# A change to a kernel

A Trainium2 kernel in raw Bass. Each change is traced through the code before it is run; then its result is given, and at the end why.

## The inputs

From the reference program:

~~~python
D_MODEL = 1024
BATCH = 1
SEQ = 512
DEPTH = 2
DEC_BATCH = 8
DEC_SEQ = 8
PAST_LEN = 1024
PAGE_SIZE = 128
N_A_LAYERS = (DEPTH + 1) // 2
N_C_LAYERS = DEPTH // 2
MIX_WIDTH = D_MODEL
S5_WIDTH = MIX_WIDTH // 2
S5_GROUP = 16
S5_GROUPS = S5_WIDTH // S5_GROUP
S5_STATE = 64
S5_DT_MIN = 0.001
S5_DT_MAX = 0.1
MOBA_HEADS = 8
MOBA_HEAD_DIM = (MIX_WIDTH - S5_WIDTH) // MOBA_HEADS
MOBA_BLOCK = 256
MOBA_TOPK = 3
MOBA_QCHUNK = 16
ROPE_THETA = 500000.0
ROPE_DIM = MOBA_HEAD_DIM // 4
HGRN_WIDTH = MIX_WIDTH // 2
HGRN_HEADS = 4
HGRN_HEAD_DIM = HGRN_WIDTH // HGRN_HEADS
HGRN_CHUNK = 64
SB_HEADS = 8
SB_HEAD_DIM = (MIX_WIDTH - HGRN_WIDTH) // SB_HEADS
SB_QBLOCK = 128
IN_A = S5_WIDTH + 3 * MOBA_HEADS * MOBA_HEAD_DIM
IN_C = 4 * HGRN_WIDTH + 3 * SB_HEADS * SB_HEAD_DIM
D_FF = 2816
CONV_W = 3
PLE_DIM = 256
POOL_NUM = 5
POOL_DEN = 4
EPS = 1e-6
NEG = -1e30
kernel_name = 'hybrid_s5_moba_hgrn2_stickbreak_step'
~~~

The reference program's inputs, by name, type and shape:

~~~text
x_prompt: float32 [1, 512, 1024]
x_sample: float32 [8, 8, 1024]
p_prompt: float32 [2, 1, 512, 256]
p_sample: float32 [2, 8, 8, 256]
cache_moba_k: float32 [1, 80, 128, 8, 64]
cache_moba_v: float32 [1, 80, 128, 8, 64]
state_s5_re: float32 [1, 8, 32, 64]
state_s5_im: float32 [1, 8, 32, 64]
state_hgrn: float32 [1, 8, 4, 128, 128]
cache_sb_k: float32 [1, 80, 128, 8, 64]
cache_sb_v: float32 [1, 80, 128, 8, 64]
state_ffn: float32 [2, 8, 2, 5632]
page_table: int32 [8, 8]
g_mix_pre: float32 [2, 1024]
g_mix_post: float32 [2, 1024]
g_ffn_pre: float32 [2, 1024]
g_ffn_post: float32 [2, 1024]
w_ffn_up: float32 [2, 1024, 5632]
w_ffn_conv: float32 [2, 3, 5632]
b_ffn_conv: float32 [2, 5632]
w_ffn_down: float32 [2, 2816, 1024]
w_ple_proj: float32 [2, 256, 1024]
w_ple_gate: float32 [2, 1024, 1024]
g_ple: float32 [2, 1024]
w_in_a: float32 [1, 1024, 2048]
w_out_a: float32 [1, 1024, 1024]
s5_a_re: float32 [1, 32, 64]
s5_a_im: float32 [1, 32, 64]
s5_log_dt: float32 [1, 32]
s5_b_re: float32 [1, 32, 64, 16]
s5_b_im: float32 [1, 32, 64, 16]
s5_c_re: float32 [1, 32, 16, 64]
s5_c_im: float32 [1, 32, 16, 64]
s5_d: float32 [1, 32, 16]
s5_w_glu: float32 [1, 512, 512]
s5_b_glu: float32 [1, 512]
w_in_c: float32 [1, 1024, 3584]
w_out_c: float32 [1, 1024, 1024]
hgrn_lb: float32 [2, 512]
g_hgrn_norm: float32 [1, 128]
~~~

## The kernel

This version passes the check below. Parts that the changes do not touch are left out, as marked.

~~~python
from contextlib import ExitStack
import concourse.bass as bass
import numpy as np
from concourse import mybir
F32 = mybir.dt.float32
F32R = mybir.dt.float32r
I32 = mybir.dt.int32
ALU = mybir.AluOpType
ACT = mybir.ActivationFunctionType
AXX = mybir.AxisListType.X
P = 128
D = 1024
KD = D // P
TP = 512
NB = 8
TS = 8
NS = NB * TS
T = TP + NS
# ... lines 19 to 21 left out
FT = DFF // P
PLE = 256
PAST = 1024
PAGE = 128
NPG = PAST // PAGE
NH = 8
HD = 64
# ... lines 29 to 36 left out
HH = 4
CL = 128
NCL = TP // CL
LEVELS = [64, 32, 16, 8, 4, 2, 1]
EPS = 1e-6
NEG = -1e30
ATT_SCALE = HD ** -0.5
# ... lines 44 to 47 left out
RAW = 4
# ... lines 49 to 59 left out
LCON = [{"cos": 0, "sin": T, "causal": 2 * T, "new": 2 * T + P},
        {"reset": 0, "level": T, "causal": T + 7 * 64, "new": T + 7 * 64 + P}]
NLCON = 2 * T + P + NB // 2 * NS
def build(nc, A):
    with ExitStack() as ctx:
        def sb(name, cols, dt=F32, parts=P):
            return ctx.enter_context(nc.sbuf_tensor("sb_" + name, [parts, cols], dt))
        def sem(name):
            return ctx.enter_context(nc.semaphore(name))
# ... lines 69 to 82 left out
        lcon = sb("lcon", NLCON)
        vec = sb("vec", DEPTH * NVEC)
        small = sb("small", 64)
        rstd = sb("rstd", T)
        pages = sb("pages", NB * NPG, I32, 1)
        arena = sb2("arena", 26300)
        psum = ctx.enter_context(nc.psum_tensor("psum", [P, 8, 512], F32))
        h = h_sb[:, :].rearrange("p (k t) -> p k t", k=KD)
        a = a_sb[:, :].rearrange("p (k t) -> p k t", k=KD)
        y = y_sb[:, :].rearrange("p (k t) -> p k t", k=KD)
# ... lines 93 to 99 stand in the diff
        eps_col = small[:, 0:1]
        one_col = small[:, 1:2]
# ... lines 102 to 105 left out
        def cut(at, n):
            return arena[:, at:at + n]
        def vcol(layer, name, k=0):
            c = layer * NVEC + VEC[name] + k
            return vec[:, c:c + 1]
        pe_stage, act_stage, dve_stage = sem("pe_stage"), sem("act_stage"), sem("dve_stage")
        x_in, con_in, lcon_in, pages_in = (sem(x) for x in ("x_in", "con_in", "lcon_in", "pages_in"))
        slab_in = [sem(f"slab_in{i}") for i in range(RING)]
        acc_ready = sem("acc_ready")
        raw_in = [sem(f"raw_in{i}") for i in range(RAW)]
        draw_in = [sem(f"draw_in{i}") for i in range(DRING)]
        wh_ready, wl_ready, xh_ready, xl_ready, part_done, h_new = (
            sem(x) for x in ("wh_ready", "wl_ready", "xh_ready", "xl_ready", "part_done", "h_new"))
        dve_step, act_step = sem("dve_step"), sem("act_step")
        sq_ready, rs_ready = sem("sq_ready"), sem("rs_ready")
        stored = sem("stored")
# ... lines 122 to 124 left out
            def do(self, ins):
                self.n += 1
                ins.then_inc(self.s, 1)
                self.eng.wait_ge(self.s, self.base + self.n)
# ... lines 129 to 134 left out
        class Engine:
# ... lines 136 to 141 left out
            def fence(self):
                self.eng.drain().then_inc(self.own, 1)
                self.stage += 1
                for s in (pe_stage, act_stage, dve_stage):
                    self.eng.wait_ge(s, self.stage)
        block = ctx.enter_context(nc.Block())
        _c = [0]
        def take(n):
            _c[0] += n
            return _c[0] - n
        zq_at = take(8 * T)
        zqk = cut(zq_at, 8 * T).rearrange("p (m t) -> p m t", m=8)
        vt = cut(take(4 * 512), 4 * 512).rearrange("p (i n) -> p i n", i=4)
        vs = cut(take(512), 512)
# ... lines 156 to 188 left out
        copied = {"act": sem("act_copied"), "dve": sem("dve_copied")}
# ... lines 190 to 197 left out
            def next(self, by="act"):
                s, held = self.n % 4, self.last[self.n % 4]
                self.n += 1
                self.count[by] += 1
                self.last[s] = (copied[by], self.count[by])
                return Tile(s, self.n, self.last[s], held)
# ... lines 204 to 253 left out
        def act_split_rhs(e, src, high, after=None):
# ... lines 255 to 266 left out
        def act_split_slab(e, n, used, off=0):
# ... lines 268 to 302 left out
        def act_norm(e, acc, src, sq, fresh=False):
# ... lines 304 to 316 left out
        def dve_norm(e, acc, src, dst, layer, gain, residual=False, ready=None):
# ... lines 318 to 341 left out
        (dt, adt, mag, mag8, kf, r, r2, sn, cs, nr, den, rden, crr, cii, u0, u1) = tiny[:16]
# ... lines 343 to 536 left out
        def pe_s5_states(e, acc):
# ... lines 538 to 560 left out
            for j in range(4):
                t = acc.next("act")
                wait_emptied(e, t)
                for g2 in range(2):
                    r0 = 64 * g2
# ... lines 566 to 641 left out
        def sp_s5_states(ld):
            ld.sp.wait_ge(mt_zero, 1)
            for j in range(4):
                ld.sp.wait_ge(kp_full, j + 1)
# ... lines 646 to 648 left out
        def pe_s5_out(e, acc):
# ... lines 650 to 653 left out
            for j in range(5):
                if j < 4:
                    t = acc.next("act")
                    wait_emptied(e, t)
                    for g2 in range(2):
                        r0 = 64 * g2
# ... lines 660 to 687 left out
        def act_s5_out(e, acc):
            for what, j, t in s5_out_tiles(acc):
# ... lines 690 to 695 left out
                else:
                    e.eng.activation(y[:, j, :].rearrange("p (c b s) -> p b s c", b=2, s=4),
                                     pair(t.s).rearrange("p b (s c) -> p b s c", s=4),
                                     ACT.Copy).then_inc(copied["act"], 1)
        def pe_glu(e, acc):
            for m in range(4):
# ... lines 702 to 705 left out
                mm_tile(e, pair(t.s), slabs[:, m // 2, 4 * (m % 2):4 * (m % 2) + 4], y, 4).then_inc(acc_ready, 1)
# ... lines 707 to 724 left out
        _c[0] = mixer_free
        kv_at = take(2 * NPG * 512)
        tmp_at = kv_at + 2 * NPG * 512
# ... lines 728 to 742 stand in the diff
                    r0, c, n = 64 * (hh % 2), hh // 2, P * (i + 1)
                    if u >= 2:
                        pe.wait_ge(prob_ready, u - 1)
                    pe.matmul(psum[:, u % 2, 0:n], zqk[r0:r0 + 64, c, i * P:(i + 1) * P], zqk[r0:r0 + 64, 4 + c, 0:n],
                              start=True, stop=True).then_inc(sco_ready, 1)
                if 1 <= u <= len(UNITS):
# ... lines 749 to 752 left out
                    for j in range(i + 1):
                        last = pe.transpose(psum[:, 2 + (u - 1) % 2, j * P:(j + 1) * P],
                                            pb[(u - 1) % 2][:, j * P:(j + 1) * P], ident)
                    last.then_inc(ptr_ready, 1)
                if u >= 2:
# ... lines 758 to 776 stand in the diff
                    n = P * (i + 1)
# ... lines 778 to 780 left out
                    act.activation(pb[u % 2][:, 0:n], psum[:, u % 2, 0:n], ACT.Exp, scale=ATT_SCALE,
                                   bias=stat[:, 2 + u % 2:3 + u % 2], accum_out=stat[:, 4 + u % 2:5 + u % 2])\
                       .then_inc(prob_ready, 1)
                if u >= 1:
# ... lines 785 to 788 left out
                    act.activation(ptb[(u - 1) % 2][:, 0:i + 1, :], psum[:, 2 + (u - 1) % 2, 0:P * (i + 1)]
# ... lines 790 to 798 stand in the diff
                    hh, i = UNITS[u]
# ... lines 800 to 808 left out
                if u >= 1:
                    w = u - 1
                    n = P * (UNITS[w][1] + 1)
                    v.wait_ge(prob_ready, w + 1)
# ... lines 813 to 965 stand in the diff
        ub = [cut(take(TU), TU) for _ in range(4)]
        cb = [cut(take(T), T) for _ in range(4)]
        fst = cut(take(2 * FT * NB * 2), 2 * FT * NB * 2).rearrange("p (m b j) -> p m b j", m=2 * FT, b=NB)
        fo_at = take(2 * FT * 18)
        fo = cut(fo_at, 2 * FT * 18).rearrange("p (m x) -> p m x", m=2 * FT)
        assert _c[0] <= 26300, _c[0]
        ptile = cut(0, 2 * T).rearrange("p (k t) -> p k t", k=2)
        fst_in, pt_in = sem("fst_in"), sem("pt_in")
        conv_a, conv_d, geg_ready, x_new = sem("conv_a"), sem("conv_d"), sem("geg_ready"), sem("x_new")
# ... lines 975 to 990 left out
        def sp_dense(ld, slot0, slabs_n, at, per=1):
# ... lines 992 to 1046 left out
        def act_up(e, acc):
# ... lines 1048 to 1053 left out
            def split_slab(i, n):
                act.wait_ge(raw_in[n % RAW], 16 * (raws[n % RAW] + 1 + n // RAW) + i * (16 * RING // RAW))
# ... lines 1056 to 1129 left out
        def sp_up(ld, n0):
            sp = ld.sp
# ... lines 1132 to 1160 left out
        def act_split_down(e, n, used=None):
# ... lines 1162 to 1278 left out
        _c[0] = mixer_free
        def heads(at, n=T):
# ... lines 1281 to 1284 left out
        s0_at = take(NB * HH * P)
        s0 = cut(s0_at, NB * HH * P).rearrange("p (b h v) -> p b h v", b=NB, h=HH)
        sp_state = cut(take(HH * P), HH * P).rearrange("p (h v) -> p h v", h=HH)
        att_at = take(HH * NCL * P)
# ... lines 1289 to 1361 left out
        def pe_hgrn(e):
# ... lines 1363 to 1371 left out
            for i, w in enumerate(LEVELS):
                pe.wait_ge(qk_ready, i + 1)
                b0 = 5 if i % 2 == 0 else 0
# ... lines 1375 to 1415 left out
            for hh in range(HH):
                b0 = 5 if hh % 2 == 0 else 0
# ... lines 1418 to 1432 left out
        def act_hgrn(e):
# ... lines 1434 to 1454 left out
            e.st.do(act.activation(ex.rearrange("p h (a n) -> p (h a) n", a=2), psum[:, :, 0:HALF], ACT.Ln,
                                   scale=1.0 / P, bias=eps_col))
            act.activation(ex, ex, ACT.Exp, scale=-0.5).then_inc(exa_ready, 1)
        def dve_hgrn(e):
# ... lines 1459 to 1462 left out
            for hh in range(HH):
                do(v.tensor_tensor_scan(out=bh[:, hh, :], data0=lcon[:, L["reset"]:L["reset"] + T], data1=bh[:, hh, :],
                                        initial=0.0, op0=ALU.mult, op1=ALU.add))
# ... lines 1466 to 1471 left out
            def add_level(i):
                w = LEVELS[i]
                b0 = 5 if i % 2 == 0 else 0
# ... lines 1475 to 1487 left out
            for i, w in enumerate(LEVELS):
                cols = T if w <= TS // 2 else TP
                def blocks(z):
# ... lines 1491 to 1494 left out
                tt(xx[:, :, :, 0:w], ref, bb[:, :, :, 0:w], ALU.subtract).then_inc(ex_ready, 1)
# ... lines 1496 to 1519 left out
            for c in range(NCL):
# ... lines 1521 to 1523 left out
                for hh in range(HH):
                    new = psum[:, 5 + c % 2, hh * P:(hh + 1) * P]
# ... lines 1526 to 1533 left out
            for hh in range(HH):
                b0 = 5 if hh % 2 == 0 else 0
                v.wait_ge(sk_mm, hh + 1)
                for b in range(NB):
                    at = TP + (b + 1) * TS - 1
                    last = v.scalar_tensor_tensor(s0[:, b, hh, :], s0[:, b, hh, :], ex[:, hh, at:at + 1],
                                                  psum[:, b0 + b // 4, (b % 4) * P:(b % 4 + 1) * P], ALU.mult, ALU.add)
                last.then_inc(sk_new, 1)
            v.wait_ge(exa_ready, len(LEVELS) + 2)
            g = vec[:, NVEC + VEC["g_hgrn"]:NVEC + VEC["g_hgrn"] + 1]
# ... lines 1544 to 1559 stand in the diff
                    r0, c, n = 64 * (hh % 2), hh // 2, TP - P * j
                    if u >= 2:
                        pe.wait_ge(zc_ready, u - 1)
                    pe.matmul(psum[:, u % 2, 0:n], zqk[r0:r0 + 64, 4 + c, j * P:(j + 1) * P], zqk[r0:r0 + 64, c, j * P:TP],
                              start=True, stop=True).then_inc(zs_ready, 1)
                if 1 <= u <= len(SBU):
# ... lines 1566 to 1572 left out
                    if j < 3:
                        pe.matmul(psum[:, 2 + b, P:n], tri, s_t[b][:, P:n], start=True, stop=False)
                        last = pe.matmul(psum[:, 2 + b, P:n], ones, r_t[b][:, P:n], start=False, stop=True)
                    last.then_inc(tt_ready, 1)
                if u >= 2:
# ... lines 1578 to 1593 stand in the diff
                    act.wait_ge(zs_ready, u + 1)
                    if u >= 2:
                        act.wait_ge(d_ready, u - 1)
                    act.activation(z_t[b][:, 0:n], psum[:, b, 0:n], ACT.Copy, scale=ATT_SCALE).then_inc(zc_ready, 1)
                if 1 <= u <= len(SBU):
# ... lines 1599 to 1601 left out
                    act.activation(e_t[b][:, 0:n], e_t[b][:, 0:n], ACT.Ln, bias=one_col).then_inc(l_ready, 1)
                if u >= 2:
                    n, b = TP - P * SBU[u - 2][1], u % 2
                    act.wait_ge(d_ready, u - 1)
# ... lines 1606 to 1617 stand in the diff
                    n, b = TP - P * SBU[u - 2][1], u % 2
                    v.wait_ge(tt_ready, u - 1)
                    if u >= 4:
                        v.wait_ge(ow_ready, u - 3)
                    tt(w_t[b][:, 0:n], z_t[b][:, 0:n], psum[:, 2 + b, 0:n], ALU.subtract).then_inc(d_ready, 1)
# ... lines 1623 to 1628 left out
                if 1 <= u <= len(SBU):
# ... lines 1630 to 1639 left out
                    if j:
                        r = r_t[1 - b]
# ... lines 1642 to 1681 stand in the diff
            sp.dma_start(h, A["x"].rearrange("(k p) t -> p k t", p=P)).then_inc(x_in, 16)
            sp.dma_start(con[:, :], A["con"]).then_inc(con_in, 16)
            sp.dma_start(vec[:, :], A["vec"]).then_inc(con_in, 16)
            sp.dma_start(small[:, :], A["small"]).then_inc(con_in, 16)
            sp.dma_start(lcon[:, :], A["lcon"][0]).then_inc(lcon_in, 16)
            for dst, name in S5_LOADS:
                sp.dma_start(dst, A[name]).then_inc(s5_in, 16)
# ... lines 1689 to 1696 left out
            sp.dma_start(pages[0:1, :], A["pages"]).then_inc(pages_in, 16)
            sp.wait_ge(pages_in, 16)
            for s in (pe_stage, act_stage, dve_stage):
                sp.wait_ge(s, 4)
# ... lines 1701 to 1713 stand in the diff
            sp.wait_ge(pe_stage, LAST)
            sp.wait_ge(act_stage, LAST)
            sp.wait_ge(dve_stage, LAST)
            stores = 0
            for dst, src in OUT:
                sp.dma_start(dst, src).then_inc(y_stored, 16)
                stores += 16
            sp.wait_ge(y_stored, stores)
        @block.gpsimd
        def _(eng):
            def ended(stage):
                for s in (pe_stage, act_stage, dve_stage):
                    eng.wait_ge(s, stage)
            def store(dst, src):
                eng.dma_start(dst, src).then_inc(stored, 16)
                eng_stores[0] += 16
            eng_stores = [0]
            ended(3)
            store(A["o_mk"], zqk[:, 4:8, :])
            store(A["o_mv"][0:TP].rearrange("(i p) n -> p i n", p=P), vt)
# ... lines 1734 to 1760 stand in the diff
        def _(eng):
            e, acc = Engine(eng, act_stage, act_step), Acc()
# ... lines 1763 to 1771 left out
            act_glu(e, acc)
# ... lines 1773 to 1780 stand in the diff
            act_proj_c(e, acc)
# ... lines 1782 to 1791 stand in the diff
        @block.vector
        def _(eng):
# ... lines 1794 to 1805 left out
            for _ in s5_out_tiles(acc):
                pass
            dve_glu(e, acc)
# ... lines 1809 to 1816 stand in the diff
            dve_proj_c(e, acc)
            e.fence()
# ... lines 1819 to 1828 stand in the diff
        @block.tensor
        def _(eng):
# ... lines 1831 to 1839 left out
            eng.wait_ge(copied["act"], acc.count["act"])
            pe_glu(e, acc)
# ... lines 1842 to 1849 stand in the diff
            e.fence()
# ... lines 1851 to 1858 stand in the diff
def tiles(v):
    return np.asarray(v).reshape(-1, P).T
def shape_constants():
# ... lines 1862 to 1871 left out
    lcon = np.zeros((2, P, NLCON), np.float32)
# ... lines 1873 to 1884 left out
    def new(ok):
# ... lines 1886 to 1904 left out
def lay_out(x):
    A = {}
# ... lines 1907 to 1941 left out
    rows, down = [], []
# ... lines 1943 to 1961 left out
def kernel(**inputs):
# ... lines 1963 to 1966 left out
    A = {n: nc.dram_tensor(n, v.shape, mybir.dt.from_np(v.dtype), kind="ExternalInput").ap() for n, v in arrays.items()}
    for n, shape in OUTS.items():
        A[n] = nc.dram_tensor(n, shape, F32, kind="ExternalOutput").ap()
    build(nc, A)
    r = run_bass_kernel_spmd(nc, [arrays], core_ids=[0]).results[0]
    def keys(v, n):
# ... lines 1973 to 1989 left out
~~~

## The check

Each version is built for the chip and then run in the instruction-level simulator with its race detector on. The run must end, and the outputs must be finite and agree with the reference within bounds. A version can fail by a data race, a semaphore race, a deadlock, NaN or inf, wrong values, a read of memory that it has not written, or a refusal by the build. The simulator fills memory that was never written with NaN and refuses most reads of bytes that still belong to an earlier tile.

## Change 1, to the kernel above

~~~diff
--- before.py
+++ after.py
@@ -93,7 +93,7 @@
         wx = arena[:, 26300 - 4 * SLAB:26300].rearrange("p (s k n) -> p s k n", s=4, k=KD)
         slabs = ring[:, :].rearrange("p (s k n) -> p s k n", s=RING, k=KD)
         dslabs = ring[:, 0:DRING * DSLAB].rearrange("p (s k n) -> p s k n", s=DRING, k=11)
-        split = [(slabs[:, 4 + 2 * i], slabs[:, 5 + 2 * i]) for i in range(2)] + [(wx[:, 2 * i], wx[:, 2 * i + 1]) for i in range(2)]
+        split = [(z[:, at + 2 * i], z[:, at + 1 + 2 * i]) for z, at in ((slabs, RAW), (wx, 0)) for i in range(2)]
         dsplit = [[z[:, at + i * DSLAB:at + (i + 1) * DSLAB].rearrange("p (k n) -> p k n", k=11) for i in range(2)]
                   for z, at in ((ring, DRING * DSLAB), (y_sb, 0))]
         ident, ones, rot, tri = (con[:, CON[x]:CON[x] + P] for x in ("ident", "ones", "rot", "tri"))
@@ -728,15 +728,132 @@
         kv = [z.rearrange("p (g n) -> p g n", g=NPG) for z in (
             cut(kv_at, NPG * 512), cut(kv_at + NPG * 512, NPG * 512),
             ring[:, RAW * SLAB:RING * SLAB], a_sb[:, 0:NPG * 512])]
-        assert _c[0] == tmp_at
-        pb = [cut(tmp_at + i * 512, 512) for i in range(2)]
-        ptb = [cut(tmp_at + (2 + i) * 512, 512).rearrange("p (j n) -> p j n", j=4) for i in range(2)]
+        NPAIR = NB // 2
+        KEYS = PAST + NS
+        _c[0] = tmp_at
+        qz_at = take(4 * NPAIR * 2 * 32)
+        qz_flat = cut(qz_at, 4 * NPAIR * 2 * 32)
+        qz = qz_flat.rearrange("p (c i s x) -> p c i s x", c=4, i=NPAIR, s=2)
+        wz = cut(take(KEYS), KEYS)
+        we = cut(take(KEYS), KEYS)
+        wt = cut(take(9 * P), 9 * P).rearrange("p (g n) -> p g n", g=9)
+        osb = cut(take(2 * P), 2 * P)
+        sst = cut(take(40), 40)
+        unit_at = _c[0]
+        s_new, s_newt, s_out = psum[:, 7, 0:NS], psum[0:NS, 7, NS:NS + P], psum[:, 7, NS + P:NS + 3 * P]
+        def between(pieces, u, last, due):
+            for x in range(u, 8 * NPAIR + 16) if u == last else [u]:
+                for i, p in enumerate(pieces):
+                    for d in due:
+                        if 8 * i + d == x:
+                            next(p, None)
+        kv_in = [sem(f"kv_in{i}") for i in range(4)]
+        queries, k_used, v_used, z_copied, bias_ready, sw_ready, wt_full, wt_ready, rden_ready, o_scaled, ot_full, y_copied = (
+            sem(x) for x in ("queries", "k_used", "v_used", "z_copied", "bias_ready", "sw_ready", "wt_full", "wt_ready",
+                             "rden_ready", "o_scaled", "ot_full", "y_copied"))
+        neg_ready, soft_ready, sub_ready = sem("neg_ready"), sem("soft_ready"), sem("sub_ready")
+        def sp_stream(eng, keys, values, layer):
+            def pair_of(i, n):
+                for s in range(2):
+                    ids = [eng.value_load(pages[0:1, bass.ds((2 * i + s) * NPG + g, 1)], min_val=0,
+                                          max_val=keys.shape[0] - 1) for g in range(NPG)]
+                    for cache, at, used in ((keys, s, k_used), (values, 2 + s, v_used)):
+                        if n is not None:
+                            eng.wait_ge(used, n + s)
+                        for g in range(NPG):
+                            src = cache[bass.ds(ids[g], 1)]
+                            src = src.rearrange("a p n -> p (a n)") if len(cache.shape) == 3 else \
+                                src.rearrange("a p c n -> p (a c n)")
+                            eng.dma_start(kv[at][:, g, :], src).then_inc(kv_in[at], 16)
+            pair_of(0, NB * layer - 1 if layer else None)
+            with eng.Fori(1, NPAIR) as i:
+                pair_of(i, NB * layer - 1 + 2 * i)
+        def pe_sample_pair(e, layer, i):
+            pe = e.eng
+            n = NPAIR * layer + i
+            if i == 0:
+                pe.wait_ge(queries, layer + 1)
+            for s in range(2):
+                for c in range(4):
+                    pe.matmul(s_new[32 * c:32 * c + 32], qz[:, c, i, s, :], zqk[:, 4 + c, TP:T],
+                              start=(s == 0), stop=(s == 1))
+            for s in range(2):
+                pe.wait_ge(kv_in[s], 16 * NPG * (n + 1))
+                keys = kv[s].rearrange("p g (c n) -> p g c n", c=4)
+                for half in range(2):
+                    for c in range(4):
+                        last = pe.matmul(psum[32 * c:32 * c + 32, 5 + half, :], qz[:, c, i, s, :],
+                                         keys[:, 4 * half:4 * half + 4, c, :], start=(s == 0), stop=(s == 1))
+                last.then_inc(k_used, 1)
+                yield
+            pe.wait_ge(sw_ready, n + 1)
+            for g in range(NPG):
+                pe.transpose(psum[:, 5 + g // 4, (g % 4) * P:(g % 4 + 1) * P], wz[:, g * P:(g + 1) * P], ident)
+            if n >= 1:
+                pe.wait_ge(y_copied, n)
+            pe.transpose(s_newt, wz[:, PAST:KEYS], ident).then_inc(wt_full, 1)
+            yield
+            pe.wait_ge(wt_ready, n + 1)
+            for s in range(2):
+                pe.wait_ge(kv_in[2 + s], 16 * NPG * (n + 1))
+                for g in range(NPG + 1):
+                    rows = P if g < NPG else NS
+                    v = kv[2 + s][:, g, :] if g < NPG else vs
+                    for c in range(4):
+                        last = pe.matmul(s_out[32 * c:32 * c + 32, s * P:(s + 1) * P],
+                                         wt[0:rows, g, 32 * c:32 * c + 32], v[0:rows, c * P:(c + 1) * P],
+                                         start=(g == 0), stop=(g == NPG))
+                last.then_inc(v_used, 1)
+                yield
+            pe.wait_ge(o_scaled, n + 1)
+            for s in range(2):
+                last = pe.transpose(s_out[:, s * P:(s + 1) * P], osb[:, s * P:(s + 1) * P], ident)
+            last.then_inc(ot_full, 1)
+            yield
+        def act_turned(e, n):
+            act = e.eng
+            act.wait_ge(wt_full, n + 1)
+            if n >= 1:
+                act.wait_ge(v_used, 2 * n)
+            act.activation(wt[:, 0:NPG, :].rearrange("p (a g) n -> p a (g n)", a=2), psum[:, 5:7, :], ACT.Copy)
+            act.activation(wt[0:NS, NPG, :], s_newt, ACT.Copy).then_inc(wt_ready, 1)
+        def dve_queries(e):
+            v = e.eng
+            e.st.do(v.memset(qz_flat, 0.0))
+            q = zqk[:, 0:4, TP:T].rearrange("p c (i s t) -> p c i s t", s=2, t=TS)
+            for s in range(2):
+                for g in range(2):
+                    at = 16 * s + 8 * g
+                    e.st.do(v.tensor_copy(qz[64 * g:64 * g + 64, :, :, s, at:at + TS], q[64 * g:64 * g + 64, :, :, s, :]))
+            v.drain().then_inc(queries, 1)
+        def dve_outputs(e, i, n, rden):
+            v = e.eng
+            v.wait_ge(v_used, 2 * n + 2)
+            if n >= 1:
+                v.wait_ge(ot_full, n)
+            if rden is None:
+                v.tensor_copy(osb, s_out).then_inc(o_scaled, 1)
+            else:
+                v.tensor_scalar(osb, s_out, rden, None, ALU.mult).then_inc(o_scaled, 1)
+            yield
+            v.wait_ge(ot_full, n + 1)
+            for s in range(2):
+                for g in range(2):
+                    at = TP + (2 * i + s) * TS
+                    o = s_out[64 * g:64 * g + 64, s * P:(s + 1) * P].rearrange("p (c x) -> p c x", c=4)
+                    last = v.tensor_copy(y[64 * g:64 * g + 64, 4:8, at:at + TS], o[:, :, 16 * s + 8 * g:16 * s + 8 * g + TS])
+            last.then_inc(y_copied, 1)
+            yield
+        pb = [cut(unit_at + i * 512, 512) for i in range(2)]
+        ptb = [cut(unit_at + (2 + i) * 512, 512).rearrange("p (j n) -> p j n", j=4) for i in range(2)]
         stat = small[:, 8:64]
         sco_ready, nmx_ready, prob_ready, pn_ready, ptr_ready, pt_ready, o_unit, o_copied = (
             sem(x) for x in ("sco_ready", "nmx_ready", "prob_ready", "pn_ready", "ptr_ready", "pt_ready", "o_unit", "o_copied"))
         UNITS = [(hh, i) for hh in range(NH) for i in range(4)]
+        DUE_A = {"pe": (4, 7, 9, 10, 11, 13), "act": (8, 9), "dve": (8, 12, 14)}
         def pe_moba_prompt(e):
             pe = e.eng
+            samples = [pe_sample_pair(e, 0, i) for i in range(NPAIR)]
             for u in range(len(UNITS) + 2):
                 if u < len(UNITS):
                     hh, i = UNITS[u]
@@ -758,19 +875,22 @@
                     hh, i = UNITS[u - 2]
                     r0, c = 64 * (hh % 2), hh // 2
                     pe.wait_ge(pt_ready, u - 1)
-                    if hh % 2 == 0 and i == 0 and c >= 2:
-                        pe.wait_ge(o_copied, c - 1)
+                    if hh % 2 == 0 and i == 0 and c >= 1:
+                        pe.wait_ge(o_copied, c)
                     for j in range(i + 1):
-                        last = pe.matmul(psum[r0:r0 + 64, 4 + c % 2, i * P:(i + 1) * P],
+                        last = pe.matmul(psum[r0:r0 + 64, 4, i * P:(i + 1) * P],
                                          vt[:, j, hh * HD:(hh + 1) * HD], ptb[u % 2][:, j, :],
                                          start=(j == 0), stop=(j == i))
                     last.then_inc(o_unit, 1)
+                between(samples, u, len(UNITS) + 1, DUE_A["pe"])
         def act_moba_prompt(e):
             act = e.eng
             def copy_out(c):
                 act.wait_ge(o_unit, 8 * (c + 1))
-                act.activation(y[:, 4 + c, 0:TP], psum[:, 4 + c % 2, :], ACT.Copy).then_inc(o_copied, 1)
+                act.activation(y[:, 4 + c, 0:TP], psum[:, 4, :], ACT.Copy).then_inc(o_copied, 1)
             act.wait_ge(stored, 16 * 5)
+            act.preload_act_table_set("natural_log_exp_and_others")
+            samples = [act_moba_sample(e, i) for i in range(NPAIR)]
             for u in range(len(UNITS) + 1):
                 if u < len(UNITS):
                     hh, i = UNITS[u]
@@ -790,9 +910,14 @@
                                    .rearrange("p (j n) -> p j n", j=i + 1), ACT.Copy).then_inc(pt_ready, 1)
                 if u >= 9 and (u - 9) % 8 == 0:
                     copy_out((u - 9) // 8)
-            copy_out(3)
+                if u == len(UNITS):
+                    copy_out(3)
+                between(samples, u, len(UNITS), DUE_A["act"])
         def dve_moba_prompt(e):
             v, do = e.eng, e.st.do
+            v.wait_ge(stored, 16 * 5)
+            dve_queries(e)
+            samples = [dve_moba_sample(e, i) for i in range(NPAIR)]
             causal = lcon[:, LCON[0]["causal"]:LCON[0]["causal"] + P]
             for u in range(len(UNITS) + 1):
                 if u < len(UNITS):
@@ -813,153 +938,48 @@
                     do(v.reciprocal(stat[:, 6 + w % 2:7 + w % 2], stat[:, 4 + w % 2:5 + w % 2]))
                     v.tensor_scalar(pb[w % 2][:, 0:n], pb[w % 2][:, 0:n], stat[:, 6 + w % 2:7 + w % 2], None, ALU.mult)\
                      .then_inc(pn_ready, 1)
-        NPAIR = NB // 2
-        KEYS = PAST + NS
-        _c[0] = tmp_at
-        qz_at = take(4 * NPAIR * 2 * 32)
-        qz_flat = cut(qz_at, 4 * NPAIR * 2 * 32)
-        qz = qz_flat.rearrange("p (c i s x) -> p c i s x", c=4, i=NPAIR, s=2)
-        wz = [cut(take(KEYS), KEYS) for _ in range(2)]
-        we = [cut(take(KEYS), KEYS) for _ in range(2)]
-        wt = [cut(take(9 * P), 9 * P).rearrange("p (g n) -> p g n", g=9) for _ in range(2)]
-        osb = cut(take(2 * P), 2 * P)
-        sst = [cut(take(40), 40) for _ in range(2)]
-        assert _c[0] <= 26300, _c[0]
-        kv_in = [sem(f"kv_in{i}") for i in range(4)]
-        queries, k_used, v_used, z_copied, bias_ready, sw_ready, wt_full, wt_ready, rden_ready, o_scaled, ot_full, y_copied = (
-            sem(x) for x in ("queries", "k_used", "v_used", "z_copied", "bias_ready", "sw_ready", "wt_full", "wt_ready",
-                             "rden_ready", "o_scaled", "ot_full", "y_copied"))
-        neg_ready, soft_ready, sub_ready = sem("neg_ready"), sem("soft_ready"), sem("sub_ready")
-        def sp_stream(eng, keys, values, layer):
-            def pair_of(i, n):
-                for s in range(2):
-                    ids = [eng.value_load(pages[0:1, bass.ds((2 * i + s) * NPG + g, 1)], min_val=0,
-                                          max_val=keys.shape[0] - 1) for g in range(NPG)]
-                    for cache, at, used in ((keys, s, k_used), (values, 2 + s, v_used)):
-                        if n is not None:
-                            eng.wait_ge(used, n + s)
-                        for g in range(NPG):
-                            src = cache[bass.ds(ids[g], 1)]
-                            src = src.rearrange("a p n -> p (a n)") if len(cache.shape) == 3 else \
-                                src.rearrange("a p c n -> p (a c n)")
-                            eng.dma_start(kv[at][:, g, :], src).then_inc(kv_in[at], 16)
-            pair_of(0, NB * layer - 1 if layer else None)
-            with eng.Fori(1, NPAIR) as i:
-                pair_of(i, NB * layer - 1 + 2 * i)
-        def pe_samples(e, layer):
-            pe = e.eng
-            pe.wait_ge(queries, layer + 1)
-            for i in range(NPAIR):
-                n = NPAIR * layer + i
-                b0 = 3 * (i % 2)
-                for s in range(2):
-                    for c in range(4):
-                        pe.matmul(psum[32 * c:32 * c + 32, b0 + 2, 0:NS], qz[:, c, i, s, :], zqk[:, 4 + c, TP:T],
-                                  start=(s == 0), stop=(s == 1))
-                for s in range(2):
-                    pe.wait_ge(kv_in[s], 16 * NPG * (n + 1))
-                    keys = kv[s].rearrange("p g (c n) -> p g c n", c=4)
-                    for half in range(2):
-                        for c in range(4):
-                            last = pe.matmul(psum[32 * c:32 * c + 32, b0 + half, :], qz[:, c, i, s, :],
-                                             keys[:, 4 * half:4 * half + 4, c, :], start=(s == 0), stop=(s == 1))
-                    last.then_inc(k_used, 1)
-                pe.wait_ge(sw_ready, n + 1)
-                for g in range(NPG):
-                    pe.transpose(psum[:, b0 + g // 4, (g % 4) * P:(g % 4 + 1) * P], wz[i % 2][:, g * P:(g + 1) * P], ident)
-                pe.transpose(psum[0:NS, b0 + 2, 0:P], wz[i % 2][:, PAST:KEYS], ident).then_inc(wt_full, 1)
-                pe.wait_ge(wt_ready, n + 1)
-                if n >= 1:
-                    pe.wait_ge(o_scaled, n)
-                for s in range(2):
-                    pe.wait_ge(kv_in[2 + s], 16 * NPG * (n + 1))
-                    for g in range(NPG + 1):
-                        rows = P if g < NPG else NS
-                        v = kv[2 + s][:, g, :] if g < NPG else vs
-                        for c in range(4):
-                            last = pe.matmul(psum[32 * c:32 * c + 32, 6, s * P:(s + 1) * P],
-                                             wt[i % 2][0:rows, g, 32 * c:32 * c + 32], v[0:rows, c * P:(c + 1) * P],
-                                             start=(g == 0), stop=(g == NPG))
-                    last.then_inc(v_used, 1)
-                pe.wait_ge(o_scaled, n + 1)
-                if n >= 1:
-                    pe.wait_ge(y_copied, n)
-                for s in range(2):
-                    last = pe.transpose(psum[:, 7, s * P:(s + 1) * P], osb[:, s * P:(s + 1) * P], ident)
-                last.then_inc(ot_full, 1)
-        def act_turned(e, i, n):
-            act = e.eng
-            b0 = 3 * (i % 2)
-            act.wait_ge(wt_full, n + 1)
-            act.activation(wt[i % 2][:, 0:NPG, :].rearrange("p (a g) n -> p a (g n)", a=2), psum[:, b0:b0 + 2, :], ACT.Copy)
-            act.activation(wt[i % 2][0:NS, NPG, :], psum[0:NS, b0 + 2, 0:P], ACT.Copy).then_inc(wt_ready, 1)
-        def dve_queries(e):
-            v = e.eng
-            e.st.do(v.memset(qz_flat, 0.0))
-            q = zqk[:, 0:4, TP:T].rearrange("p c (i s t) -> p c i s t", s=2, t=TS)
-            for s in range(2):
-                for g in range(2):
-                    at = 16 * s + 8 * g
-                    e.st.do(v.tensor_copy(qz[64 * g:64 * g + 64, :, :, s, at:at + TS], q[64 * g:64 * g + 64, :, :, s, :]))
-            v.drain().then_inc(queries, 1)
-        def dve_outputs(e, i, n, rden):
-            v = e.eng
-            v.wait_ge(v_used, 2 * n + 2)
-            if n >= 1:
-                v.wait_ge(ot_full, n)
-            if rden is None:
-                v.tensor_copy(osb, psum[:, 6, 0:2 * P]).then_inc(o_scaled, 1)
-            else:
-                v.tensor_scalar(osb, psum[:, 6, 0:2 * P], rden, None, ALU.mult).then_inc(o_scaled, 1)
-            v.wait_ge(ot_full, n + 1)
-            for s in range(2):
-                for g in range(2):
-                    at = TP + (2 * i + s) * TS
-                    o = psum[64 * g:64 * g + 64, 7, s * P:(s + 1) * P].rearrange("p (c x) -> p c x", c=4)
-                    last = v.tensor_copy(y[64 * g:64 * g + 64, 4:8, at:at + TS], o[:, :, 16 * s + 8 * g:16 * s + 8 * g + TS])
-            last.then_inc(y_copied, 1)
-        def act_moba_sample(e):
-            act = e.eng
-            act.preload_act_table_set("natural_log_exp_and_others")
-            for i in range(NPAIR):
-                b0, w, m = 3 * (i % 2), wz[i % 2], sst[i % 2]
-                act.wait_ge(bias_ready, i + 1)
-                for j in range(4):
-                    act.activation(w[:, 256 * j:256 * j + 256], psum[:, b0 + j // 2, 256 * (j % 2):256 * (j % 2) + 256],
-                                   ACT.Exp, scale=ATT_SCALE, bias=m[:, 20 + j:21 + j], accum_out=m[:, 24 + j:25 + j])
-                act.activation(w[:, PAST:KEYS], w[:, PAST:KEYS], ACT.Exp, bias=m[:, 19:20], accum_out=m[:, 28:29])\
-                   .then_inc(sw_ready, 1)
-                act_turned(e, i, i)
-        def dve_moba_sample(e):
-            v, do = e.eng, e.st.do
+                between(samples, u, len(UNITS), DUE_A["dve"])
+        def act_moba_sample(e, i):
+            act, w, m = e.eng, wz, sst
+            act.wait_ge(bias_ready, i + 1)
+            for j in range(4):
+                act.activation(w[:, 256 * j:256 * j + 256], psum[:, 5 + j // 2, 256 * (j % 2):256 * (j % 2) + 256],
+                               ACT.Exp, scale=ATT_SCALE, bias=m[:, 20 + j:21 + j], accum_out=m[:, 24 + j:25 + j])
+            act.activation(w[:, PAST:KEYS], w[:, PAST:KEYS], ACT.Exp, bias=m[:, 19:20], accum_out=m[:, 28:29])\
+               .then_inc(sw_ready, 1)
+            yield
+            act_turned(e, i)
+            yield
+        def dve_moba_sample(e, i):
+            v, do, w, m = e.eng, e.st.do, wz, sst
             tt = v.tensor_tensor
-            dve_queries(e)
-            for i in range(NPAIR):
-                b0, w, m = 3 * (i % 2), wz[i % 2], sst[i % 2]
-                sums, eq, late, pen, mx, nmx, bias, den = (m[:, 0:4], m[:, 4:8], m[:, 8:12], m[:, 12:16], m[:, 30:36],
-                                                           m[:, 19:20], m[:, 20:24], m[:, 24:29])
-                v.wait_ge(k_used, 2 * i + 2)
-                new = lcon[:, LCON[0]["new"] + NS * i:LCON[0]["new"] + NS * (i + 1)]
-                do(v.scalar_tensor_tensor(w[:, PAST:KEYS], psum[:, b0 + 2, 0:NS], ATT_SCALE, new, ALU.mult, ALU.add))
-                blocks = psum[:, b0:b0 + 2, :].rearrange("p b n -> p (b n)").rearrange("p (j x) -> p j x", j=4)
-                do(v.tensor_reduce(sums, blocks, AXX, ALU.add))
-                do(v.tensor_reduce(mx[:, 0:4], blocks, AXX, ALU.max))
-                do(v.tensor_reduce(mx[:, 4:5], w[:, PAST:KEYS], AXX, ALU.max))
-                do(v.tensor_reduce(m[:, 16:17], sums, AXX, ALU.min))
-                do(v.tensor_scalar(eq, sums, m[:, 16:17], None, ALU.is_le))
-                do(v.memset(late[:, 3:4], 0.0))
-                for j in (2, 1, 0):
-                    do(tt(late[:, j:j + 1], late[:, j + 1:j + 2], eq[:, j + 1:j + 2], ALU.max))
-                do(tt(eq, eq, late, ALU.is_gt))
-                do(v.tensor_scalar(pen, eq, NEG, None, ALU.mult))
-                do(v.scalar_tensor_tensor(mx[:, 0:4], mx[:, 0:4], ATT_SCALE, pen, ALU.mult, ALU.add))
-                do(v.tensor_reduce(m[:, 17:18], mx[:, 0:5], AXX, ALU.max))
-                do(v.tensor_scalar(nmx, m[:, 17:18], -1.0, None, ALU.mult))
-                v.tensor_scalar(bias, pen, nmx, None, ALU.add).then_inc(bias_ready, 1)
-                v.wait_ge(sw_ready, i + 1)
-                do(v.tensor_reduce(m[:, 18:19], den, AXX, ALU.add))
-                do(v.reciprocal(m[:, 29:30], m[:, 18:19]))
-                dve_outputs(e, i, i, m[:, 29:30])
+            sums, eq, late, pen, mx, nmx, bias, den = (m[:, 0:4], m[:, 4:8], m[:, 8:12], m[:, 12:16], m[:, 30:36],
+                                                       m[:, 19:20], m[:, 20:24], m[:, 24:29])
+            v.wait_ge(k_used, 2 * i + 2)
+            if i >= 1:
+                v.wait_ge(wt_full, i)
+            new = lcon[:, LCON[0]["new"] + NS * i:LCON[0]["new"] + NS * (i + 1)]
+            do(v.scalar_tensor_tensor(w[:, PAST:KEYS], s_new, ATT_SCALE, new, ALU.mult, ALU.add))
+            blocks = psum[:, 5:7, :].rearrange("p b n -> p (b n)").rearrange("p (j x) -> p j x", j=4)
+            do(v.tensor_reduce(sums, blocks, AXX, ALU.add))
+            do(v.tensor_reduce(mx[:, 0:4], blocks, AXX, ALU.max))
+            do(v.tensor_reduce(mx[:, 4:5], w[:, PAST:KEYS], AXX, ALU.max))
+            do(v.tensor_reduce(m[:, 16:17], sums, AXX, ALU.min))
+            do(v.tensor_scalar(eq, sums, m[:, 16:17], None, ALU.is_le))
+            do(v.memset(late[:, 3:4], 0.0))
+            for j in (2, 1, 0):
+                do(tt(late[:, j:j + 1], late[:, j + 1:j + 2], eq[:, j + 1:j + 2], ALU.max))
+            do(tt(eq, eq, late, ALU.is_gt))
+            do(v.tensor_scalar(pen, eq, NEG, None, ALU.mult))
+            do(v.scalar_tensor_tensor(mx[:, 0:4], mx[:, 0:4], ATT_SCALE, pen, ALU.mult, ALU.add))
+            do(v.tensor_reduce(m[:, 17:18], mx[:, 0:5], AXX, ALU.max))
+            do(v.tensor_scalar(nmx, m[:, 17:18], -1.0, None, ALU.mult))
+            v.tensor_scalar(bias, pen, nmx, None, ALU.add).then_inc(bias_ready, 1)
+            yield
+            v.wait_ge(sw_ready, i + 1)
+            do(v.tensor_reduce(m[:, 18:19], den, AXX, ALU.add))
+            do(v.reciprocal(m[:, 29:30], m[:, 18:19]))
+            yield from dve_outputs(e, i, i, m[:, 29:30])
         ff = cut(0, FT * T).rearrange("p (m t) -> p m t", m=FT)
         _c[0] = FT * T
         TU = 2 + TP + NB * (2 + TS)
@@ -1544,16 +1564,17 @@
             f = "p h t -> p (h t)"
             do(v.scalar_tensor_tensor(y_sb[:, 0:HH * T], kh.rearrange(f), g, ex.rearrange(f), ALU.mult, ALU.mult))
             do(tt(y_sb[:, 0:HH * T], y_sb[:, 0:HH * T], gh.rearrange(f), ALU.mult))
-        z_t, e_t, s_t = ([cut(tmp_at + (2 * j + i) * 512, 512) for i in range(2)] for j in range(3))
-        assert tmp_at + 3072 <= s0_at
-        r_t = [cut(att_at + i * 512, 512) for i in range(2)]
-        w_t = [cut(att_at + 1024, 512), rstd[:, 0:512]]
+        z_t, e_t, s_t, r_t = ([cut(unit_at + (2 * j + i) * 512, 512) for i in range(2)] for j in range(4))
+        w_t = [cut(unit_at + 4096, 512), rstd[:, 0:512]]
+        assert unit_at + 4096 + 512 <= 26300
+        DUE_C = {"pe": (4, 7, 11, 12, 13, 15), "act": (8, 9, 10, 11), "dve": (8, 10, 14, 16)}
         zs_ready, zc_ready, nz_ready, l_ready, sp_ready, tt_ready, d_ready, w_ready, ow_ready, ocp_ready = (
             sem(x) for x in ("zs_ready", "zc_ready", "nz_ready", "l_ready", "sp_ready", "tt_ready", "d_ready", "w_ready",
                              "ow_ready", "ocp_ready"))
         SBU = [(hh, j) for hh in range(NH) for j in (3, 2, 1, 0)]
         def pe_sb_prompt(e):
             pe = e.eng
+            samples = [pe_sample_pair(e, 1, i) for i in range(NPAIR)]
             for u in range(len(SBU) + 2):
                 if u < len(SBU):
                     hh, j = SBU[u]
@@ -1578,16 +1599,18 @@
                     hh, j = SBU[u - 2]
                     r0, c, n = 64 * (hh % 2), hh // 2, TP - P * j
                     pe.wait_ge(w_ready, u - 1)
-                    if hh % 2 == 0 and j == 3 and c >= 2:
-                        pe.wait_ge(ocp_ready, c - 1)
-                    pe.matmul(psum[r0:r0 + 64, 4 + c % 2, j * P:TP], vt[:, j, hh * HD:(hh + 1) * HD], w_t[u % 2][:, 0:n],
+                    if hh % 2 == 0 and j == 3 and c >= 1:
+                        pe.wait_ge(ocp_ready, c)
+                    pe.matmul(psum[r0:r0 + 64, 4, j * P:TP], vt[:, j, hh * HD:(hh + 1) * HD], w_t[u % 2][:, 0:n],
                               start=(j == 3), stop=True, skip_group_check=True).then_inc(ow_ready, 1)
+                between(samples, u, len(SBU) + 1, DUE_C["pe"])
         def act_sb_prompt(e):
             act = e.eng
             act.preload_act_table_set("natural_log_exp_and_others")
             def copy_out(c):
                 act.wait_ge(ow_ready, 8 * (c + 1))
-                act.activation(y[:, 4 + c, 0:TP], psum[:, 4 + c % 2, :], ACT.Copy).then_inc(ocp_ready, 1)
+                act.activation(y[:, 4 + c, 0:TP], psum[:, 4, :], ACT.Copy).then_inc(ocp_ready, 1)
+            samples = [act_sb_sample(e, i) for i in range(NPAIR)]
             for u in range(len(SBU) + 2):
                 if u < len(SBU):
                     n, b = TP - P * SBU[u][1], u % 2
@@ -1606,12 +1629,14 @@
                     if u >= 4:
                         act.wait_ge(ow_ready, u - 3)
                     act.activation(w_t[b][:, 0:n], w_t[b][:, 0:n], ACT.Exp).then_inc(w_ready, 1)
-                if u >= 11 and (u - 11) % 8 == 0:
-                    copy_out((u - 11) // 8)
-            copy_out(3)
+                if u >= 9 and (u - 9) % 8 == 0:
+                    copy_out((u - 9) // 8)
+                between(samples, u, len(SBU) + 1, DUE_C["act"])
         def dve_sb_prompt(e):
             v, do = e.eng, e.st.do
             tt = v.tensor_tensor
+            dve_queries(e)
+            samples = [dve_sb_sample(e, i) for i in range(NPAIR)]
             causal = lcon[:, LCON[1]["causal"]:LCON[1]["causal"] + P]
             for u in range(len(SBU) + 2):
                 if u >= 2:
@@ -1642,40 +1667,41 @@
                         do(v.tensor_copy(r[:, P:2 * P], s_t[b][:, 0:P]))
                         if j < 3:
                             do(tt(r[:, 2 * P:n + P], s_t[b][:, P:n], r_t[b][:, P:n], ALU.add))
-        def act_sb_sample(e):
-            act = e.eng
-            act.preload_act_table_set("natural_log_exp_and_others")
-            for i in range(NPAIR):
-                b0, z, x = 3 * (i % 2), wz[i % 2], we[i % 2]
-                act.wait_ge(k_used, NB + 2 * i + 2)
-                act.activation(z[:, 0:PAST].rearrange("p (a n) -> p a n", a=2), psum[:, b0:b0 + 2, :], ACT.Copy,
-                               scale=ATT_SCALE).then_inc(z_copied, 1)
-                act.wait_ge(neg_ready, i + 1)
-                e.st.do(act.activation(x, x, ACT.Exp))
-                act.activation(x, x, ACT.Ln, bias=one_col).then_inc(soft_ready, 1)
-                act.wait_ge(sub_ready, i + 1)
-                act.activation(z, z, ACT.Exp).then_inc(sw_ready, 1)
-                act_turned(e, i, NPAIR + i)
-        def dve_sb_sample(e):
-            v, do = e.eng, e.st.do
+                between(samples, u, len(SBU) + 1, DUE_C["dve"])
+        def act_sb_sample(e, i):
+            act, z, x = e.eng, wz, we
+            act.wait_ge(k_used, NB + 2 * i + 2)
+            act.activation(z[:, 0:PAST].rearrange("p (a n) -> p a n", a=2), psum[:, 5:7, :], ACT.Copy,
+                           scale=ATT_SCALE).then_inc(z_copied, 1)
+            yield
+            act.wait_ge(neg_ready, i + 1)
+            e.st.do(act.activation(x, x, ACT.Exp))
+            act.activation(x, x, ACT.Ln, bias=one_col).then_inc(soft_ready, 1)
+            yield
+            act.wait_ge(sub_ready, i + 1)
+            act.activation(z, z, ACT.Exp).then_inc(sw_ready, 1)
+            yield
+            act_turned(e, NPAIR + i)
+            yield
+        def dve_sb_sample(e, i):
+            v, do, z, x = e.eng, e.st.do, wz, we
             tt, stt = v.tensor_tensor, v.scalar_tensor_tensor
-            dve_queries(e)
-            ones_row = one_col.to_broadcast([P, KEYS])
-            for i in range(NPAIR):
-                b0, z, x = 3 * (i % 2), wz[i % 2], we[i % 2]
-                v.wait_ge(k_used, NB + 2 * i + 2)
-                new = lcon[:, LCON[1]["new"] + NS * i:LCON[1]["new"] + NS * (i + 1)]
-                do(stt(z[:, PAST:KEYS], psum[:, b0 + 2, 0:NS], ATT_SCALE, new, ALU.mult, ALU.add))
-                v.wait_ge(z_copied, i + 1)
-                stt(x, z, -1.0, z, ALU.mult, ALU.min).then_inc(neg_ready, 1)
-                v.wait_ge(soft_ready, i + 1)
-                do(stt(x, z, 0.0, x, ALU.max, ALU.add))
-                do(v.tensor_tensor_scan(out=x[:, ::-1], data0=ones_row, data1=x[:, ::-1], initial=0.0,
-                                        op0=ALU.mult, op1=ALU.add))
-                tt(z, z, x, ALU.subtract).then_inc(sub_ready, 1)
-                dve_outputs(e, i, NPAIR + i, None)
+            v.wait_ge(k_used, NB + 2 * i + 2)
+            v.wait_ge(wt_full, NPAIR + i)
+            new = lcon[:, LCON[1]["new"] + NS * i:LCON[1]["new"] + NS * (i + 1)]
+            do(stt(z[:, PAST:KEYS], s_new, ATT_SCALE, new, ALU.mult, ALU.add))
+            v.wait_ge(z_copied, i + 1)
+            stt(x, z, -1.0, z, ALU.mult, ALU.min).then_inc(neg_ready, 1)
+            yield
+            v.wait_ge(soft_ready, i + 1)
+            do(stt(x, z, 0.0, x, ALU.max, ALU.add))
+            do(v.tensor_tensor_scan(out=x[:, ::-1], data0=one_col.to_broadcast([P, KEYS]), data1=x[:, ::-1], initial=0.0,
+                                    op0=ALU.mult, op1=ALU.add))
+            tt(z, z, x, ALU.subtract).then_inc(sub_ready, 1)
+            yield
+            yield from dve_outputs(e, i, NPAIR + i, None)
         y_stored = sem("y_stored")
-        LAST = 19
+        LAST = 17
         OUT = [(A["o_h"].rearrange("(k p) t -> p k t", p=P), h)]
         @block.sync
         def _(sp):
@@ -1701,13 +1727,13 @@
             sp_stream(sp, A["moba_k"], A["moba_v"], 0)
             at = sp_layer_end(ld, at)
             for s in (pe_stage, act_stage, dve_stage):
-                sp.wait_ge(s, 6)
+                sp.wait_ge(s, 5)
             sp.dma_start(lcon[:, :], A["lcon"][1]).then_inc(lcon_in, 16)
             sp_proj_c(ld, at + 1)
             at += 1 + 30
             sp_split_first(ld)
             for s in (pe_stage, act_stage, dve_stage):
-                sp.wait_ge(s, 12)
+                sp.wait_ge(s, 11)
             sp.wait_ge(stored, 16 * 11)
             sp_stream(sp, A["sb_k"], A["sb_v"], 1)
             sp_layer_end(ld, at)
@@ -1734,27 +1760,27 @@
             store(A["o_mv"][TP:T], vs[0:NS, :])
             store(A["o_s5r"], s5o[0])
             store(A["o_s5i"], s5o[1])
-            ended(6)
+            ended(5)
             eng.dma_start(fst, A["ffn_st"][0]).then_inc(fst_in, 16)
+            ended(7)
+            store(A["o_ffn"][0], fo)
             ended(8)
-            store(A["o_ffn"][0], fo)
-            ended(9)
             eng.dma_start(ptile, A["p"][0].rearrange("(k p) t -> p k t", p=P)).then_inc(pt_in, 16)
-            ended(11)
+            ended(10)
             eng.wait_ge(stored, 16 * 6)
             eng.dma_start(s0, A["hgrn_st"]).then_inc(hg_in, 16)
             store(A["o_sk"], zqk[:, 4:8, :])
             store(A["o_sv"][0:TP].rearrange("(i p) n -> p i n", p=P), vt)
             store(A["o_sv"][TP:T], vs[0:NS, :])
-            ended(12)
+            ended(11)
             store(A["o_hg"][:, 0:HH, :], sp_state)
             store(A["o_hg"][:, HH:, :].rearrange("p (b h) v -> p b h v", b=NB), s0)
-            ended(14)
+            ended(12)
             eng.wait_ge(stored, 16 * 11)
             eng.dma_start(fst, A["ffn_st"][1]).then_inc(fst_in, 16)
-            ended(16)
+            ended(14)
             store(A["o_ffn"][1], fo)
-            ended(17)
+            ended(15)
             eng.dma_start(ptile, A["p"][1].rearrange("(k p) t -> p k t", p=P)).then_inc(pt_in, 16)
             eng.wait_ge(stored, eng_stores[0])
         @block.scalar
@@ -1773,8 +1799,6 @@
             e.fence()
             act_moba_prompt(e)
             e.fence()
-            act_moba_sample(e)
-            e.fence()
             act_layer_end(e, acc, 0)
             act_pre_norm(e, acc)
             eng.wait_ge(stored, 16 * 6)
@@ -1782,10 +1806,8 @@
             e.fence()
             act_hgrn(e)
             e.fence()
+            eng.wait_ge(stored, 16 * 11)
             act_sb_prompt(e)
-            e.fence()
-            eng.wait_ge(stored, 16 * 11)
-            act_sb_sample(e)
             e.fence()
             act_layer_end(e, acc, 1)
             e.fence()
@@ -1809,8 +1831,6 @@
             e.fence()
             dve_moba_prompt(e)
             e.fence()
-            dve_moba_sample(e)
-            e.fence()
             dve_layer_end(e, acc, 0)
             dve_norm(e, acc, h, y, 1, "g_mix_pre", ready=x_new)
             eng.wait_ge(stored, 16 * 6)
@@ -1819,10 +1839,8 @@
             eng.wait_ge(lcon_in, 32)
             dve_hgrn(e)
             e.fence()
+            eng.wait_ge(stored, 16 * 11)
             dve_sb_prompt(e)
-            e.fence()
-            eng.wait_ge(stored, 16 * 11)
-            dve_sb_sample(e)
             e.fence()
             dve_layer_end(e, acc, 1)
             e.fence()
@@ -1842,8 +1860,6 @@
             e.fence()
             pe_moba_prompt(e)
             e.fence()
-            pe_samples(e, 0)
-            e.fence()
             pe_layer_end(e, acc)
             pe_norm(e, acc, a)
             pe_proj_c(e, acc)
@@ -1851,8 +1867,6 @@
             pe_hgrn(e)
             e.fence()
             pe_sb_prompt(e)
-            e.fence()
-            pe_samples(e, 1)
             e.fence()
             pe_layer_end(e, acc)
             e.fence()
~~~

### Trace

1. Hunks in order.
 - `split`: same four pairs, rewritten as one comprehension.
 - Arena: `wz`, `we`, `wt`, `sst` become single. `pb`/`ptb` move to `unit_at`.
 - PSUM: `s_new` is bank 7 columns 0:64, `s_newt` is bank 7 columns 64:192 on partitions 0:64, `s_out` is bank 7 columns 192:448. Keys use banks 5 and 6.
 - Samples become generators stepped by `between` with `DUE_A` and `DUE_C`.
 - Prompt output uses bank 4 only, with waits on `o_copied`/`ocp_ready` from c >= 1.
 - DVE waits for `stored` 80 and runs `dve_queries` before the layer 0 prompt.
 - Layer 1: `z_t`..`r_t` and `w_t[0]` move to `unit_at`; `copy_out` moves from u = 11 to u = 9.
 - Stage numbers drop by one or two; LAST goes 19 to 17. Four engine bodies lose two fences each.

2. `split`. With RAW = 4 the pairs are slabs (4,5), (6,7), then wx (0,1), (2,3), as before. Closed.

3. Space. From `tmp_at`: 1024 + 1088 + 1088 + 1152 + 256 + 40 = 4648 columns, then 4608 for layer 1, in all 9256. The old sum was 8016, so growth is 1240 columns, 4960 bytes. `mixer_free` is in left-out lines. The printed takes give 4608 + 2048 + 512 = 7168; if that is `mixer_free`, the end is 7168 + 8192 + 9256 = 24616, under 26300. The new assert guards the rest.

4. Stages. Old 5 and 6 (prompt, samples) become 5. Old 11 (proj_c) becomes 10, old 12 (hgrn) becomes 11, old 13 and 14 become 12, old 16 and 17 become 14 and 15. Every `ended` and sync wait matches. The layer 1 `lcon` load waits for stage 5, after the last layer 0 read of `new`. `stored` reaches 16 * 11 after `ended(11)`, which all engines pass before waiting on it. Closed.

5. Can the interleave deadlock in layer 0? Sample 0:
 - PE pieces at 4, 7, 9, 10, 11, 13; ACT at 8, 9; DVE at 8, 12, 14.
 - DVE at 8 needs `k_used` 2, from PE at 7. ACT at 8 needs `bias_ready` from DVE at 8. PE at 9 needs `sw_ready` from ACT at 8. ACT at 9 needs `wt_full` from PE at 9.
 - ACT's `copy_out(0)` at u = 9 needs `o_unit` 8, issued by PE in unit step 9 before its sample piece. PE's first c = 1 product at u = 10 needs `o_copied` 1.
 - DVE at 12 needs `v_used` 2, from PE at 11. PE at 13 needs `o_scaled` 1, from DVE at 12. DVE at 14 needs `ot_full` 1.
 - Sample 1: PE at 17 waits `y_copied` 1, from DVE at 14.
 - Sample 3 ends at 37 on PE and 38 on DVE; the flush runs to 47.
 No cycle appears.

6. Layer 1: PE at 4, 7, 11, 12, 13, 15; ACT at 8, 9, 10, 11; DVE at 8, 10, 14, 16. `neg_ready` (DVE 8), `soft_ready` (ACT 9), `sub_ready` (DVE 10), `sw_ready` (ACT 10), `wt_full` (PE 11), `wt_ready` (ACT 11) follow forward. `copy_out` at u = 9 follows the `w_ready` increment of unit 7 in the same ACT step, so PE can raise `ow_ready` to 8. The last `copy_out` falls at u = 33. Closed.

7. Are single SBUF buffers reused too early?
 - `wz`: DVE waits `wt_full` i (layer 1: NPAIR + i), and ACT's layer 0 exponentials follow `bias_ready`. ACT's layer 1 copy waits `k_used` NB + 2i + 2, issued at PE 8i + 7, after the prior transposes at 8(i-1) + 11; MATMULs complete in program order.
 - `wt`: `v_used` 2n. `osb`: `ot_full` n. `sst`: the next sample's DVE piece follows its wait on `sw_ready`.
 All closed.

8. Accumulation bits in bank 7. Each `start` clears bits over the bank in its quadrant. The s = 0 group of `s_out` finishes before s = 1 starts, and `s_new` groups open and close inside piece 0. No open group loses its bits. In layer 1, at x = 12, sample 0's values s = 0 precede sample 1's `s_new`, both closed. Values are safe.

9. Banks 5 and 6. Keys of sample i+1 at PE x = 8i + 12 come after `pe.wait_ge(wt_ready, n + 1)` in piece 3, so ACT's turned read of both banks is finished. Bank 4: `pe.wait_ge(o_copied, c)` precedes the first write of each c. Closed.

10. Bank 7 holds three regions read by two engines. Which PE writes can meet a read?
 - `s_newt` transpose: after `sw_ready`, which follows DVE's read of `s_new`, and after `pe.wait_ge(y_copied, n)`. Closed.
 - `s_out` products: after `wt_ready`, ACT's read of `s_newt`. Closed.
 - `osb` transposes: after `o_scaled`. Closed.
 - `s_new` of the next sample: `if i == 0: pe.wait_ge(queries, layer + 1)` is the only wait before it. With i = 1 there is none.

11. Layer 0, samples 0 and 1. PE raises `v_used` to 2 at x = 11. At x = 12 = 8 * 1 + 4 it runs sample 1's piece 0: eight matmuls to `s_new[32 * c:32 * c + 32]`, bank 7, all four quadrants. PE waits for `o_scaled` 1 only at x = 13. DVE at x = 12 executes `v.wait_ge(v_used, 2)` and `v.tensor_scalar(osb, s_out, rden, ...)`, a read of bank 7 on all 128 partitions.

12. Does a prompt wait order the two by chance? PE at u = 12 waits `prob_ready` 11 and `pt_ready` 11, both ACT work of earlier steps. The wait before the transposes of unit 11 is left out; even one on `pn_ready` 12 would be satisfied by DVE's prompt part of u = 12, which stands before `between`. `o_scaled` 1 comes after it. In the other direction, the read needs only `v_used` 2, raised before the `s_new` matmuls. So neither side is ordered, and the prompt step brings both engines there at about the same time. The same occurs at x = 20 and 28.

13. Are the bytes disjoint, and does that help? Columns 0:64 against 192:448 are disjoint, so values would not mix by address. The Trainium skill's PSUM page states that a TensorE write and a VectorE read on one bank and quadrant at once are a collision, even at disjoint columns, and asks for guarding by bank and quadrant, not by address.

14. Layer 1 for comparison: sample i+1's `s_new` is at 8i + 12, before `v_used` completes at 8i + 13, and no PE piece writes bank 7 until `o_scaled` is waited at 8i + 15. DVE's read at 14 is covered there. The hole belongs to `DUE_A` only.

15. Weighing. Stage renumbering, buffer reuse and the wait graph close. The remaining fault is the unordered pair in bank 7 in layer 0: PE's `s_new` write for sample i+1 against DVE's `s_out` read for sample i. The missing order holds on every schedule; actual overlap depends on timing, and an address-only detector would let it go. The forecast is a PSUM bank conflict, reported as a data race.

Verdict before the run: it fails with a data race (chance of passing: 27 in 100).

### Result

The version failed with a data race.

~~~text
PsumBankConflict: PSUM bank conflict (core 0): DVE READ(psum) and the earlier PE WRITE(psum) both use PSUM bank 7, partitions 0-31, and nothing orders them: the earlier instruction is PE instruction #987 and engine DVE is only synchronized with PE instructions through #975.
Prior Instruction I-9035 :  PE Matmult out=[dt.float32@psum_set+3584:[[4096, 32], [1, 64]]] in=[dt.float32@sb_arena_set+2816:[[26300, 128], [1, 64]], dt.float32@sb_arena_set+15456:[[26300, 128], [1, 32]]] start_tensor_calc=False stop_tensor_calc=True tile_size=(128, 32) tile_position=(0, 0) 
Current Instruction I-4535 : DVE TensorScalarPtr wait:S[v_used]>=2 out=[dt.float32@sb_arena_set+19712:[[26300, 128], [1, 256]]] in=[dt.float32@psum_set+3776:[[4096, 128], [1, 256]], dt.float32@sb_arena_set+19997:[[26300, 128], [1, 1]]] op0=AluOpType.mult reverse0=False op1=AluOpType.bypass reverse1=False apply_transpose=False is_tensor_scalar_addr=False is_scalar_tensor_tensor=False is_tensor_tensor_scan=False negate_second_output=False  update:S[o_scaled]++1
~~~

## Trying a fix

Steps 10 to 12 found it: the message's PE #987 is a `s_new` matmul, its DVE read the `osb` scaling after `v_used` 2. In layer 0, PE must wait for `o_scaled` i before sample i's `s_new`; layer 1 must not, because its DVE read comes later.

~~~diff
--- before.py
+++ after.py
@@ -774,4 +774,6 @@
             if i == 0:
                 pe.wait_ge(queries, layer + 1)
+            elif layer == 0:
+                pe.wait_ge(o_scaled, i)
             for s in range(2):
                 for c in range(4):
~~~

At step 12 the wait needs DVE's scaling of sample 0, which needs `v_used` 2 from step 11 and prompt scores that PE issues before its sample piece, so no cycle forms. The later `y` read follows `ot_full`, which follows `s_new`. Layer 1 keeps its order, where a wait for the previous sample's scaling would deadlock before `v_used`. The risk left is a second conflict in left-out prompt lines or the reused arena. Chance of passing: 84 in 100.

The patched version passed the check.

The run confirms that a wait on `o_scaled` before sample i's `s_new` in layer 0 is enough, and that layer 1's order held without it; the patched version was not run on a chip. The patch cures the fault. It gives up an overlap: the key products of s = 0, in banks 5 and 6, now also wait for the previous sample's scaling. The forecast's point that DVE waits for prompt scores rests on left-out lines.

## Why change 1 failed

The rule that decides is on the PSUM page of the Trainium skill: engines must be kept apart by bank and quadrant, not by address, so a TensorE write and a VectorE read at the same time collide at disjoint columns too. Before the change, sample 1's `s_new` went to bank 5 (`b0 + 2`) and `s_out` stood in bank 6. A chip would be harmed wherever the two overlap in time, with error 1004 and wrong data read.

The trace in hindsight. Steps 10 to 13 decided it, and they hold.

Step 1 is false in "Four engine bodies lose two fences each": three do (scalar, vector, tensor). The verdict does not use it.

Recounted and right: 4648 + 4608 = 9256 columns, growth 1240, and further pairs at x = 20 and 28. Step 3 guessed `mixer_free` = 7168. The message agrees, since that puts `qz` at 15360, and the matmul's operand 15456 lies 96 columns in, at i = 1, s = 1; `osb` lands at 19712.

Step 12 left open an unprinted wait before the transposes. The message settles that it orders nothing here. Step 14's comparison also shaped the repair: the patched version waits in layer 0 only.

To carry over. When several small regions are packed into one PSUM bank and their work is interleaved, list each access to the bank against every access to it by another engine that touches the same quadrant, whatever the columns; reads against reads count too. For each pair find the wait, including for iterations where a guard such as `if i == 0` skips it.
